# A change to a kernel

A Trainium2 kernel in raw Bass. Each change is traced through the code before it is run; then its result is given, and at the end why.

## The inputs

From the reference program:

~~~python
D_MODEL = 1024
BATCH = 1
SEQ = 256
DEPTH = 2
HEAD_DIM = 64
SB_HEADS = 8
DIFF_HEADS = 4
SB_WIDTH = SB_HEADS * HEAD_DIM
DIFF_QK_WIDTH = DIFF_HEADS * 2 * HEAD_DIM
DIFF_VDIM = 2 * HEAD_DIM
DIFF_WIDTH = DIFF_HEADS * DIFF_VDIM
MIX_WIDTH = SB_WIDTH + DIFF_WIDTH
QKV_WIDTH = 3 * SB_WIDTH + 2 * DIFF_QK_WIDTH + DIFF_WIDTH
SPLITS = [SB_WIDTH, 2 * SB_WIDTH, 3 * SB_WIDTH,
          3 * SB_WIDTH + DIFF_QK_WIDTH, 3 * SB_WIDTH + 2 * DIFF_QK_WIDTH]
Q_BLOCK = 128
N_BUCKETS = 32
MAX_DISTANCE = 128
D_FF_DENSE = 2816
N_EXPERTS = 8
TOP_K = 2
D_FF_EXPERT = 3584
MOE_BLOCK = 128
N_DENSE = (DEPTH + 1) // 2
N_MOE = DEPTH // 2
NORM_EPS = 1e-6
kernel_name = "hybrid_stickbreak_diffattn_moe"
_drawn_inputs = setup_inputs
def setup_inputs(seed: int = 0) -> dict:
    key = jax.random.key(seed)
    ks = jax.random.split(key, 24)
    f32 = jnp.float32
    nrm = lambda k, shape, s: jax.random.normal(k, shape, f32) * s
    gain = lambda k, shape: 1.0 + 0.02 * jax.random.normal(k, shape, f32)
    return {
        "x": jax.random.normal(ks[0], (BATCH, SEQ, D_MODEL), f32),
        "w_in": nrm(ks[1], (DEPTH, D_MODEL, QKV_WIDTH), D_MODEL ** -0.5),
        "w_out": nrm(ks[2], (DEPTH, MIX_WIDTH, D_MODEL), MIX_WIDTH ** -0.5),
        "attn_norm": gain(ks[3], (DEPTH, D_MODEL)),
        "ffn_norm": gain(ks[4], (DEPTH, D_MODEL)),
        "sb_out_norm": gain(ks[5], (DEPTH, HEAD_DIM)),
        "diff_subln": gain(ks[6], (DEPTH, DIFF_VDIM)),
        "lambda_q1": nrm(ks[7], (DEPTH, HEAD_DIM), 0.1),
        "lambda_k1": nrm(ks[8], (DEPTH, HEAD_DIM), 0.1),
        "lambda_q2": nrm(ks[9], (DEPTH, HEAD_DIM), 0.1),
        "lambda_k2": nrm(ks[10], (DEPTH, HEAD_DIM), 0.1),
        "rel_bias": nrm(ks[11], (N_BUCKETS, DIFF_HEADS), 0.5),
        "dense_w_gate": nrm(ks[12], (N_DENSE, D_MODEL, D_FF_DENSE), D_MODEL ** -0.5),
        "dense_w_up": nrm(ks[13], (N_DENSE, D_MODEL, D_FF_DENSE), D_MODEL ** -0.5),
        "dense_w_down": nrm(ks[14], (N_DENSE, D_FF_DENSE, D_MODEL), D_FF_DENSE ** -0.5),
        "router_w": nrm(ks[15], (N_MOE, D_MODEL, N_EXPERTS), D_MODEL ** -0.5),
        "expert_w_gate": nrm(ks[16], (N_MOE, N_EXPERTS, D_MODEL, D_FF_EXPERT), D_MODEL ** -0.5),
        "expert_w_up": nrm(ks[17], (N_MOE, N_EXPERTS, D_MODEL, D_FF_EXPERT), D_MODEL ** -0.5),
        "expert_w_down": nrm(ks[18], (N_MOE, N_EXPERTS, D_FF_EXPERT, D_MODEL), D_FF_EXPERT ** -0.5),
        "final_norm": gain(ks[19], (D_MODEL,)),
    }
def setup_inputs(seed=0):
    import zlib
    import numpy as np
    out = dict(_drawn_inputs(seed))
    spreads = {}
    factors = {'lambda_q2': 3.016, 'final_norm': 2.843}
    for name, (base, spread) in spreads.items():
        noise = np.random.default_rng([zlib.crc32(name.encode()), seed]).standard_normal(out[name].shape)
        drawn = base * np.exp(spread * noise) if base else spread * noise
        out[name] = __import__('jax').numpy.asarray(drawn.astype(out[name].dtype))
    for name, factor in factors.items():
        out[name] = (out[name] * factor).astype(out[name].dtype)
    return out
~~~

## The kernel

This version passes the check below. Parts that the changes do not touch are left out, as marked.

~~~python
from contextlib import ExitStack
import math
import numpy as np
import concourse.bass as bass
from concourse import mybir
F32 = mybir.dt.float32
F32R = mybir.dt.float32r
BF16 = mybir.dt.bfloat16
I32 = mybir.dt.int32
ALU = mybir.AluOpType
ACT = mybir.ActivationFunctionType
AX = mybir.AxisListType
P = 128
D = 1024
S = 256
TT = S // P
# ... lines 17 to 22 left out
FE = 3584
NE = 8
EPS = 1e-6
CH = 512
# ... lines 27 to 34 left out
E_CH = FE // CH
PROJ = 12
WOUT = 4
DENSE_GU = 4 * D_FULL + 2
# ... lines 39 to 46 left out
NOT_CHOSEN = 1000.0
# ... lines 48 to 51 left out
C_ID, C_NTRI, C_NONE, C_TRIS, C_ONE, C_IOTA = (P * i for i in range(6))
C_REV = 6 * P
C_E = C_REV + NE
C_LE = C_E + NE
# ... lines 56 to 89 left out
def build(nc, x, w_in, w_out, attn_norm, ffn_norm, sb_out_norm, diff_subln, lambda_q1, lambda_k1,
          lambda_q2, lambda_k2, rel_bias, dense_w_gate, dense_w_up, dense_w_down, router_w,
          expert_w_gate, expert_w_up, expert_w_down, final_norm, consts, out):
    with ExitStack() as ctx:
        def sb(name, shape, dt=F32, stack=ctx):
            return stack.enter_context(nc.sbuf_tensor(name, shape, dt))
        def sem(name):
            return ctx.enter_context(nc.semaphore(name))
# ... lines 98 to 101 left out
        hn = sb("hn", [P, TT, D])
# ... lines 103 to 113 left out
        ps = ctx.enter_context(nc.psum_tensor("ps", [P, 8, 512], F32))
# ... lines 115 to 117 left out
        with ExitStack() as phase:
# ... lines 119 to 136 left out
            with ExitStack() as early:
                lam_in = sb("lam_in", [P, 4, DEPTH, HD], F32, early)
                lam_pr = sb("lam_pr", [P, 2, DEPTH, HD], F32, early)
                lam_s = sb("lam_s", [P, 2, DEPTH], F32, early)
                lam_e = sb("lam_e", [P, 2, DEPTH], F32, early)
                lam_d = sb("lam_d", [P, DEPTH], F32, early)
                bkt = sb("bkt", [N_BUCKETS + 1, 384 + DF_HEADS], F32, early)
                vrow = sb("vrow", [DF_HEADS, 384], F32, early)
                flip = sb("flip", [P, P], F32, early)
            att = sp_("att", [P, 2, 2, ZW])
            wd = sp_("wd", [P, 2, S])
        with ExitStack() as phase:
            hT_hi = sb("hT_hi", [P, FT, S], F32R, phase)
            hT_lo = sb("hT_lo", [P, FT, S], F32R, phase)
            zero = sb("zero", [P, D], F32, phase)
        until_experts.close()
        with ExitStack() as phase:
            def se(name, shape, dt=F32):
                return sb(name, shape, dt, phase)
            xe_hi = se("xe_hi", [P, KT, P], F32R)
            xe_lo = se("xe_lo", [P, KT, P], F32R)
            with ExitStack() as first_block:
                rows3 = sb("rows3", [P, 3, TT, D], BF16, first_block)
                rest = sb("rest", [P, TT, D], F32, first_block)
            y_of = se("y_of", [P, 2, TT, D])
            ye_hi = se("ye_hi", [P, D], F32R)
            with ExitStack() as router:
                rT = sb("rT", [P, KT, S], F32, router)
            xrow = se("xrow", [P, D])
            yrow = se("yrow", [P, D])
# ... lines 167 to 174 stand in the diff
            rw = se("rw", [P, KT, NE])
            lgT = se("lgT", [NE, S])
            lg = se("lg", [P, TT, NE])
# ... lines 178 to 186 stand in the diff
            counts = se("counts", [P, 2, P], BF16)
            gg1, gg = se("gg1", [P, TT, NE]), se("gg", [P, TT, NE])
            pm1, posm0, posm = se("pm1", [P, TT, NE]), se("posm0", [P, TT, NE]), se("posm", [P, TT, NE])
            cnt = se("cnt", [P, NE])
            nb1, nb2, nbe = se("nb1", [P, NE]), se("nb2", [P, NE]), se("nbe", [P, NE])
# ... lines 192 to 209 left out
        x_rows = nc.dram_tensor("x_rows", (MAX_BLOCKS * P, D), F32, kind="Internal").ap()
        y_rows = nc.dram_tensor("y_rows", (MAX_BLOCKS * P, D), F32, kind="Internal").ap()
# ... lines 212 to 217 left out
        iota = cst[:, C_IOTA:C_IOTA + P]
        raw_in = [sem(f"raw_in{i}") for i in range(RAW)]
        hi_ready, lo_ready, piece_used = sem("hi_ready"), sem("lo_ready"), sem("piece_used")
        x_in = [sem("x_in0"), sem("x_in1")]
        cst_in, small_in, lam_ld, bkt_in = (sem(n) for n in ("cst_in", "small_in", "lam_ld", "bkt_in"))
        ident_in = sem("ident_in")
        rw_in = sem("rw_in")
        gain_first, gain_in = sem("gain_first"), sem("gain_in")
        x_done, tile0_done = [sem("x_done0"), sem("x_done1")], sem("tile0_done")
        eps_done, row_rstd_done = sem("eps_done"), sem("row_rstd_done")
        row_ss_done = sem("row_ss_done")
        ss_done, head_sums, head_rstd_done, sb_rows = (sem(n) for n in ("ss_done", "head_sums", "head_rstd_done", "sb_rows"))
        rows_done = [sem("rows_done0"), sem("rows_done1")]
        t_done, t_hi, t_lo = sem("t_done"), sem("t_hi"), sem("t_lo")
        proj_saved, proj_saved2 = sem("proj_saved"), sem("proj_saved2")
        z_done, absz_done, ln_done, sp_done, spm_done, tri_done, a_done, am_done, pv_done = (
            sem(n) for n in ("z_done", "absz_done", "ln_done", "sp_done", "spm_done", "tri_done", "a_done", "am_done", "pv_done"))
        z0_done, zd0_done, v_df_saved = sem("z0_done"), sem("zd0_done"), sem("v_df_saved")
        sbo_saved = sem("sbo_saved")
        zd_done, mx_done, e_done, w_done, wt_done, wt_saved, pvd_done = (
            sem(n) for n in ("zd_done", "mx_done", "e_done", "w_done", "wt_done", "wt_saved", "pvd_done"))
        lam_sum, lam_exp = sem("lam_sum"), sem("lam_exp")
        vrow_mm, vrow_done, scratch_done, bias_in = sem("vrow_mm"), sem("vrow_done"), sem("scratch_done"), sem("bias_in")
        bias_mm, bias_done = sem("bias_mm"), sem("bias_done")
        silu_done, hid_done, hT_hi_done, hT_lo_done = (
            sem(n) for n in ("silu_done", "hid_done", "hT_hi_done", "hT_lo_done"))
        rT_done, lg_done, gap_done, ge_done, chosen_done, pos_done, tab_done = (
            sem(n) for n in ("rT_done", "lg_done", "gap_done", "ge_done", "chosen_done", "pos_done", "tab_done"))
        lgT_done, lgT_saved = sem("lgT_done"), sem("lgT_saved")
        part_done, rest_done = sem("part_done"), sem("rest_done")
        ga_done, ga_hi, ga_lo = sem("ga_done"), sem("ga_hi"), sem("ga_lo")
        esilu_done, ehid_done, et_done, eh_hi, eh_lo = (
            sem(n) for n in ("esilu_done", "ehid_done", "et_done", "eh_hi", "eh_lo"))
        y_hi, y_lo = sem("y_hi"), sem("y_lo")
        sc_done = [sem("sc_done0"), sem("sc_done1")]
        hot_t, hot_saved, hot_ready, last_hot = (sem(n) for n in ("hot_t", "hot_saved", "hot_ready", "last_hot"))
        zero_set, zeroed, dest_done, x_sent, xrow_in = (
            sem(n) for n in ("zero_set", "zeroed", "dest_done", "x_sent", "xrow_in"))
        y_saved, y_sent, row_done, row_kept = (sem(n) for n in ("y_saved", "y_sent", "row_done", "row_kept"))
        y_got = [[sem(f"y_got{i}{t}") for t in range(TT)] for i in range(2)]
        out_rows, out_sent = sem("out_rows"), sem("out_sent")
        dve_chain, act_chain = sem("dve_chain"), sem("act_chain")
# ... lines 260 to 267 left out
        def halves(view, col):
            return [view[:, 4 * h:4 * h + 4, col:col + CH] for h in range(2)]
        sources = []
        for l in range(DEPTH):
            for u in range(PROJ // 2):
                sources += halves(win_v[l], u * CH)
            per_unit = [halves(wout_v[l], u * CH) for u in range(WOUT // 2)]
# ... lines 275 to 291 left out
        AT = {k: i for i, k in enumerate(ORDER)}
# ... lines 293 to 302 left out
        def split_lo(dve, n, b=None):
            dve.wait_ge(hi_ready, nth(n + 1, b))
            nc.vector.tensor_tensor(w_lo[:, n % SPL, :], raw[:, n % RAW, :],
                                    w_hi[:, n % SPL, :].bitcast(F32), ALU.subtract).then_inc(lo_ready, 1)
        block = ctx.enter_context(nc.Block())
        @block.sync
        def _(sp):
# ... lines 310 to 363 left out
            load_block(final, bass.ds(sp.value_load(ebi[0:1, bass.ds(final, 1)], min_val=0, max_val=NE - 1), 1),
                       last_block=True)
            for t in range(TT):
                sp.wait_ge(out_rows, t + 1)
                sp.dma_start(out[0, t * P:t * P + P, :], hn[:, t, :]).then_inc(out_sent, 16)
            sp.wait_ge(out_sent, 16 * TT)
        @block.gpsimd
        def _(pool):
            norms = [attn_norm[0], ffn_norm[0], attn_norm[1], ffn_norm[1], final_norm]
            def load_gain(m):
                pool.wait_ge(rows_done[1], [None, 1, 3, 4, 6][m])
# ... lines 375 to 379 left out
            def causal(tile, parity):
                for h in range(2):
                    v = tile[:, parity, h].rearrange("p (a q) -> p a q", q=P)[:, 0:3:2, :]
                    last = nc.gpsimd.affine_select(out=v, in_=v, compare_op=ALU.is_gt, fill=0.0, base=0,
                                                   pattern=[[0, 2], [1, P]], channel_multiplier=-1)
                return last
            for l in range(DEPTH):
# ... lines 387 to 396 left out
                for t in range(TT):
                    h = hn[:, t, 0:HALF].rearrange("p (h d) -> p h d", d=HD)
                    nc.gpsimd.tensor_tensor(h, h, g_sb[:, l, :].unsqueeze(1).to_broadcast([P, SB_HEADS, HD]),
                                            ALU.mult).then_inc(sb_rows, 1)
                if l == 0:
                    load_gain(2)
                    nc.gpsimd.memset(zero[:], 0.0).then_inc(zero_set, 1)
                    load_gain(3)
            pool.wait_ge(piece_used, MOE0)
            pool.dma_start(rw[:], router_w[0].rearrange("(k p) e -> p k e", p=P)).then_inc(rw_in, 16)
            for t in range(TT):
                pool.wait_ge(rows_done[t], 6)
                nc.gpsimd.tensor_copy(rows3[:, 0, t], hn[:, t]).then_inc(part_done, 1)
            pool.wait_ge(part_done, TT + 1)
            nc.gpsimd.tensor_tensor(rows3[:, 2], rest[:], rows3[:, 1], ALU.subtract).then_inc(rest_done, 1)
            load_gain(4)
            pool.wait_ge(zeroed, 32 * MAX_BLOCKS)
            pool.wait_ge(dest_done, 1)
            for i in range(2):
                for t in range(TT):
                    pool.indirect_dma_start(x_rows, bass.IndirectOffsetOnAxis(ap=dest_i[:, i, t:t + 1], axis=0),
                                            hn[:, t, :], None).then_inc(x_sent, 16)
# ... lines 419 to 422 left out
            nc.gpsimd.tensor_tensor(row_at[:], dest[:], inside[:], ALU.mult).then_inc(row_kept, 1)
# ... lines 424 to 431 left out
        def _(pe):
            def mm3(o, s_hi, s_lo, m_hi, m_lo, start, stop):
                pe.matmul(o, s_hi, m_hi, start=start, stop=False, skip_group_check=True)
                pe.matmul(o, s_hi, m_lo, start=False, stop=False, skip_group_check=True)
                return pe.matmul(o, s_lo, m_hi, start=False, stop=stop, skip_group_check=True)
# ... lines 437 to 439 left out
            def columns_out(n, bank, half, k_tiles=4, width=CH):
                hi, lo = piece(n)
# ... lines 442 to 449 left out
            def rows_out(n, bank, half, ends=False):
                hi, lo = piece(n)
# ... lines 452 to 460 left out
            def turn_rows(r, banks=range(4)):
                for t in range(TT):
                    if len(banks) == 4:
                        pe.wait_ge(rows_done[t], r + 1)
# ... lines 465 to 471 left out
            for l in range(DEPTH):
# ... lines 473 to 491 left out
                def add_stays(g):
                    pe.wait_ge(spm_done, PAIRS * l + g + 1)
                    for m in range(2):
                        bank = ps[:, (4, 2)[g % 2] + m, :]
                        pe.matmul(bank[:, 0:ZW], neg_tri, spl[:, g % 2, m, :], start=False, stop=False, skip_group_check=True)
                        last = pe.matmul(bank[:, P:S], neg_one, spl[:, g % 2, m, S:ZW], start=False, stop=True,
                                         skip_group_check=True)
# ... lines 499 to 593 left out
                for t in range(TT):
                    pe.wait_ge(rows_done[t], 3 * l + 2)
# ... lines 596 to 600 left out
                if l == 0:
# ... lines 602 to 616 left out
                    for i in range(DENSE_DN):
                        hi, lo = piece(PROJ + WOUT + DENSE_GU + i)
                        if i % 2 == 0:
                            pe.wait_ge(hT_lo_done, i // 2 + 1)
                        for t in range(TT):
                            for f in range(2):
                                ff = 2 * i + f
                                for c in range(2):
                                    at = f * D + c * CH
                                    last = mm3(ps[:, 2 * t + c, :], hT_hi[:, ff, t * P:t * P + P], hT_lo[:, ff, t * P:t * P + P],
                                               hi[:, at:at + CH], lo[:, at:at + CH], start=(ff == 0), stop=(ff == FT - 1))
# ... lines 628 to 632 left out
                pe.wait_ge(rT_done, k // 2 + 1)
                last = pe.matmul(ps[0:NE, 0, 0:S], rw[:, k, :], rT[:, k, :], start=(k == 0), stop=(k == KT - 1))
            last.then_inc(lgT_done, 1)
            pe.wait_ge(lgT_saved, 1)
            for t in range(TT):
                last = pe.transpose(ps[:, 2, t * NE:t * NE + NE], lgT[:, t * P:t * P + P], ident[0:NE, 0:NE])
            last.then_inc(lg_done, 1)
            pe.wait_ge(chosen_done, 1)
            pe.matmul(ps[:, 1, 0:NE], counts[:, 0, :], chosen[:, 0, :], start=True, stop=True, skip_group_check=True)
            pe.matmul(ps[:, 1, NE:2 * NE], counts[:, 0, :], chosen[:, 1, :], start=True, stop=False, skip_group_check=True)
            pe.matmul(ps[:, 1, NE:2 * NE], counts[:, 1, :], chosen[:, 0, :], start=False, stop=True, skip_group_check=True)
            pe.matmul(ps[:, 1, 2 * NE:3 * NE], counts[:, 1, :], chosen[:, 0, :], start=True, stop=False, skip_group_check=True)
            pe.matmul(ps[:, 1, 2 * NE:3 * NE], counts[:, 1, :], chosen[:, 1, :], start=False, stop=True,
                      skip_group_check=True).then_inc(pos_done, 1)
            def turn_gathered(b):
                pe.wait_ge(xrow_in, b * 16 + 16)
                for j in range(2):
                    for q in range(4):
                        k = 4 * j + q
                        last = pe.transpose(ps[:, 1 + 2 * j, q * P:q * P + P], xrow[:, k * P:k * P + P], ident)
                    last.then_inc(ga_done, 1)
            def gather():
                pe.wait_ge(hot_ready, 1)
                for j in range(2):
                    for q in range(4):
                        k = 4 * j + q
                        for t in range(TT):
                            for part in range(3):
                                last = pe.matmul(ps[:, 1 + 2 * j, q * P:q * P + P], rows3[:, part, t, k * P:k * P + P],
                                                 onehot[:, t, :], start=(t == 0 and part == 0), stop=(t == 1 and part == 2),
                                                 skip_group_check=True)
                    last.then_inc(ga_done, 1)
            def scatter(t, bank=6):
                for c in range(2):
                    for part in (ye_hi, ye_lo):
                        last = pe.matmul(ps[:, bank + c, :], onehotT[:, t, :], part[:, c * CH:c * CH + CH],
                                         start=(part is ye_hi), stop=(part is ye_lo), skip_group_check=True)
                last.then_inc(sc_done[t], 1)
            def expert_block(b, first, last_block=False):
                def expert_in(kind, c, half):
                    n = MOE0 + AT[(kind, c, half)]
                    hi, lo = piece(n, b)
# ... lines 675 to 677 left out
                    for k in range(4):
                        kk = 4 * half + k
                        last = mm3(ps[:, bank, :], xe_hi[:, kk, :], xe_lo[:, kk, :], hi[:, k * CH:k * CH + CH],
                                   lo[:, k * CH:k * CH + CH], start=(kk == 0), stop=(kk == KT - 1))
                    last.then_inc(piece_used, 1)
                def turn_hidden(c):
                    pe.wait_ge(ehid_done, b * E_CH + c + 1)
                    for f in range(4):
                        last = pe.transpose(ps[:, 7, f * P:f * P + P], hid[:, c % 2, f * P:f * P + P], ident)
                    last.then_inc(et_done, 1)
                def expert_down(c, half):
                    hi, lo = piece(MOE0 + AT[("down", c, half)], b)
                    if half == 0:
                        pe.wait_ge(eh_lo, b * E_CH + c + 1)
                    for f in range(2):
# ... lines 693 to 706 stand in the diff
                        for t in range(TT):
                            last = pe.transpose(ps[:, 6, t * P:t * P + P], hot32[:, t, :], ident)
                        last.then_inc(hot_t, 1)
                    if c == E_CH - 1 and not last_block:
                        turn_gathered(b)
                    if c < E_CH:
                        expert_in("up", c, 0)
                        expert_in("up", c, 1)
                    if c == 1 and not first:
# ... lines 716 to 721 stand in the diff
            expert_block(0, True)
            pe.wait_ge(tab_done, 1)
            final = pe.value_load(nbi[0:1, 0:1], min_val=3, max_val=MAX_BLOCKS - 1)
            with pe.Fori(1, final) as b:
                expert_block(b, False)
            expert_block(final, False, last_block=True)
            pe.wait_ge(y_lo, 1)
# ... lines 729 to 732 left out
        def _(act):
# ... lines 734 to 736 left out
            def link(ins):
                steps[0] += 1
                ins.then_inc(act_chain, 1)
                act.wait_ge(act_chain, steps[0])
            def copy(dst, src, scale=1.0):
                return nc.scalar.activation(dst, src, ACT.Copy, scale=scale)
            def both(banks):
                return banks.rearrange("p a s -> p (a s)")
# ... lines 745 to 747 left out
            def row_norms(m):
                for t in range(TT):
# ... lines 750 to 754 left out
                    nc.scalar.activation(hn[:, t, :], xs[:, t, :], ACT.Square, accum_out=row_ss[:, one]).then_inc(row_ss_done, 1)
                    act.wait_ge(row_ss_done, TT * m + t + 1)
                    inverse_root(row_rstd[:, one], row_ln[:, one], row_ss[:, one], D).then_inc(row_rstd_done, 1)
            def turned(r, banks=range(4)):
                for j in banks:
                    act.wait_ge(t_done, 4 * r + j + 1)
                    dst, done = (rT, rT_done) if r == 5 else (aT_hi, t_hi)
                    copy(both(dst[:, 2 * j:2 * j + 2, :]), ps[:, 4 + j, :]).then_inc(done, 1)
            nc.scalar.preload_act_table_set("natural_log_exp_and_others")
            for l in range(DEPTH):
# ... lines 765 to 787 left out
                copy(both(qk_sb[:, 0:4, :]), both(ps[:, 0:2, :]), HD ** -0.5).then_inc(proj_saved, 1)
# ... lines 789 to 796 left out
                copy(both(v_sb[:]), both(ps[:, 0:2, :])).then_inc(proj_saved, 1)
# ... lines 798 to 802 left out
                copy(both(qk_df[:, 0:4, :]), both(ps[:, 0:2, :]), HD ** -0.5).then_inc(proj_saved, 1)
# ... lines 804 to 807 left out
                copy(both(qk_df[:, 4:8, :]), both(ps[:, 0:2, :])).then_inc(proj_saved, 1)
# ... lines 809 to 822 left out
                nc.scalar.activation(sq, both(ps[:, 6:8, :]), ACT.Square).then_inc(ss_done, 1)
                for i in range(2, STEPS + 3):
# ... lines 825 to 829 left out
                    if j >= 0:
                        act.wait_ge(wt_done, STEPS * l + j + 1)
                        copy(wT[:, j % 2, 0:P * (j % 2 + 1)], ps[:, 2 + j % 2, 0:P * (j % 2 + 1)]).then_inc(wt_saved, 1)
# ... lines 833 to 837 left out
                nc.scalar.activation(sq, both(ps[:, 6:8, :]), ACT.Square).then_inc(ss_done, 1)
# ... lines 839 to 847 left out
                if l == 0:
                    for n in range(D_FULL + 1):
# ... lines 850 to 857 left out
                        width = D_REST * TT if last_chunk else 2 * CH
                        act.wait_ge(piece_used, min(g + 4, PROJ + WOUT + DENSE_GU))
                        h = hn[:, n % 2, 0:width]
                        nc.scalar.activation(h, both(ps[:, bank:bank + 2, :])[:, 0:width], ACT.Silu).then_inc(silu_done, 1)
                        if last_chunk:
                            split_hi(act, PROJ + WOUT + DENSE_GU + 2)
                        act.wait_ge(hid_done, n + 1)
                        copy(both(hT_hi[:, 4 * n:4 * n + width // S, :]), h).then_inc(hT_hi_done, 1)
                    for i in range(PROJ + WOUT + DENSE_GU + 3, LAYER1 + 2):
                        split_hi(act, i)
                    nc.scalar.preload_act_table_set("natural_log_exp_and_others")
            act.wait_ge(rest_done, 1)
            copy(rows3[:, 1], rest[:]).then_inc(part_done, 1)
            act.wait_ge(gap_done, 1)
            nc.scalar.activation(ed[:], dm[:], ACT.Exp).then_inc(ge_done, 1)
            nc.scalar.preload_act_table(ACT.Silu)
            def gathered(count):
                for j in range(2):
                    act.wait_ge(ga_done, (count - 1) * 2 + j + 1)
                    copy(both(xe_hi[:, 4 * j:4 * j + 4, :]), ps[:, 1 + 2 * j, :]).then_inc(ga_hi, 1)
            def output_hi(b):
                act.wait_ge(piece_used, nth(MOE0, b))
                copy(ye_hi[:], both(ps[:, 4:6, :])).then_inc(y_hi, 1)
            def output_rows(b):
                act.wait_ge(piece_used, nth(MOE0, b))
                copy(yrow[:], both(ps[:, 4:6, :])).then_inc(y_saved, 1)
            def expert_block(b, first, last_block=False):
# ... lines 885 to 890 left out
                for c in range(E_CH + 1):
                    if c < E_CH:
# ... lines 893 to 899 left out
                    if 2 <= c < E_CH:
                        hi_of("gate", c, 1)
                    if c < E_CH:
                        hi_of("up", c, 0)
# ... lines 904 to 917 stand in the diff
            final = act.value_load(nbi[0:1, 0:1], min_val=3, max_val=MAX_BLOCKS - 1)
            with act.Fori(1, final) as b:
                expert_block(b, False)
            expert_block(final, False, last_block=True)
# ... lines 922 to 926 left out
        def _(dve):
            steps = [0]
            def link(ins):
                steps[0] += 1
                ins.then_inc(dve_chain, 1)
                dve.wait_ge(dve_chain, steps[0])
            V = nc.vector
            def both(banks):
                return banks.rearrange("p a s -> p (a s)")
            def mean_square(v, sums, size):
                return V.tensor_scalar(v, sums, 1.0 / size, EPS, ALU.mult, ALU.add)
            def refine(fine, y, v, tmp):
                link(V.scalar_tensor_tensor(out=tmp, in0=y, scalar=-0.5, in1=y, op0=ALU.mult, op1=ALU.mult))
                link(V.tensor_tensor(fine, tmp, v, ALU.mult))
                link(V.scalar_tensor_tensor(out=fine, in0=fine, scalar=1.5, in1=y, op0=ALU.add, op1=ALU.mult))
            def normalise(m, t):
# ... lines 943 to 949 left out
                V.scalar_tensor_tensor(out=hn[:, t, :], in0=xs[:, t, :], scalar=row_fine[:, t:t + 1],
                                       in1=gain[:], op0=ALU.mult, op1=ALU.mult).then_inc(
                                           out_rows if m == 4 else rows_done[t], 1)
            def turned(r, banks=range(4)):
                for j in banks:
                    dve.wait_ge(t_hi, 4 * r + j + 1)
                    V.tensor_tensor(both(aT_lo[:, 2 * j:2 * j + 2, :]), ps[:, 4 + j, :],
                                    both(aT_hi[:, 2 * j:2 * j + 2, :]).bitcast(F32), ALU.subtract).then_inc(t_lo, 1)
            V.memset(eps[:], EPS).then_inc(eps_done, 1)
            for l in range(DEPTH):
# ... lines 960 to 973 left out
                def softplus(g):
                    dve.wait_ge(ln_done, PAIRS * l + g + 1)
                    bank = (4, 2)[g % 2]
                    V.scalar_tensor_tensor(out=spl[:, g % 2], in0=ps[:, bank:bank + 2, 0:ZW], scalar=0.0, in1=ab[:, g % 2],
                                           op0=ALU.max, op1=ALU.add).then_inc(sp_done, 1)
                if l == 0:
                    dve.wait_ge(lam_ld, 16 * 4)
                    link(V.tensor_tensor(lam_pr[:], lam_in[:, 0:2], lam_in[:, 2:4], ALU.mult))
                    V.tensor_reduce(lam_s[:], lam_pr[:], AX.X, ALU.add).then_inc(lam_sum, 1)
# ... lines 983 to 988 left out
                V.tensor_copy(both(qk_sb[:, 4:8, :]), both(ps[:, 2:4, :])).then_inc(proj_saved2, 1)
# ... lines 990 to 999 left out
                if l == 0:
                    dve.wait_ge(bias_mm, 1)
                    V.tensor_copy(bias[:].rearrange("p h k -> p (h k)"), both(ps[:, 6:8, :])).then_inc(bias_done, 1)
# ... lines 1003 to 1014 left out
                def scores(s):
# ... lines 1016 to 1021 left out
                    V.tensor_reduce(mx[:, s % 3, :], z, AX.X, ALU.max, negate=True).then_inc(mx_done, 1)
                def weigh(s):
# ... lines 1024 to 1030 left out
                    V.scalar_tensor_tensor(out=wd[:, s % 2, 0:n_k], in0=zb[:, s % 4, 1, 0:n_k], scalar=coef[:, s % 3, :],
                                           in1=zb[:, s % 4, 0, 0:n_k], op0=ALU.mult, op1=ALU.add).then_inc(w_done, 1)
# ... lines 1033 to 1038 left out
                V.tensor_copy(both(v_df[:]), both(ps[:, 0:2, :])).then_inc(v_df_saved, 1)
# ... lines 1040 to 1044 left out
                for i in range(2, STEPS + 2):
# ... lines 1046 to 1048 left out
                    if i == 2:
                        dve.wait_ge(ss_done, 2 * l + 1)
                        V.tensor_reduce(head_ss[:], sq.rearrange("p (a d) -> p a d", d=HD), AX.X, ALU.add).then_inc(head_sums, 1)
# ... lines 1052 to 1066 left out
                V.tensor_tensor(head_ss[:, 0:8], head_ss[:, 8:16], r0s[:].rearrange("p t h -> p (t h)"), ALU.mult).then_inc(head_sums, 1)
# ... lines 1068 to 1076 left out
                for t in range(TT):
                    V.tensor_tensor(rows(HALF, t, DF_HEADS), rows(HALF, t, DF_HEADS),
                                    g_df[:, l, :].unsqueeze(1).to_broadcast([P, DF_HEADS, 2 * HD]), ALU.mult).then_inc(rows_done[t], 1)
# ... lines 1080 to 1086 left out
                for t in range(TT):
# ... lines 1088 to 1092 left out
                    V.tensor_tensor(xv, xv, ps[:, 2 + t, :], ALU.add).then_inc(x_done[t], 1)
                for t in range(TT):
                    normalise(2 * l + 1, t)
                if l == 0:
# ... lines 1097 to 1099 left out
                    for n in range(D_FULL + 1):
# ... lines 1101 to 1108 left out
                        width = D_REST * TT if last_chunk else 2 * CH
                        dve.wait_ge(silu_done, n + 1)
                        h = hn[:, n % 2, 0:width]
                        V.tensor_tensor(h, h, both(ps[:, bank:bank + 2, :])[:, 0:width], ALU.mult).then_inc(hid_done, 1)
# ... lines 1113 to 1115 left out
                        V.tensor_tensor(both(hT_lo[:, 4 * n:4 * n + width // S, :]), h,
                                        both(hT_hi[:, 4 * n:4 * n + width // S, :]).bitcast(F32),
                                        ALU.subtract).then_inc(hT_lo_done, 1)
                    for i in range(PROJ + WOUT + DENSE_GU + 3, LAYER1 + 1):
                        split_lo(dve, i)
                    for t in range(TT):
                        if t == 0:
                            dve.wait_ge(tile0_done, 2)
                        else:
                            dve.wait_ge(piece_used, LAYER1)
                        V.tensor_tensor(xs[:, t, :], xs[:, t, :], both(ps[:, 2 * t:2 * t + 2, :]), ALU.add).then_inc(x_done[t], 1)
                    for t in range(TT):
                        normalise(2, t)
            V.tensor_copy(counts[:].rearrange("p a k -> p (a k)"), cst[:, C_TRIS:C_TRIS + 2 * P])
            split_lo(dve, MOE0 + 1)
            dve.wait_ge(part_done, TT)
            V.tensor_tensor(rest[:], hn[:], rows3[:, 0], ALU.subtract).then_inc(rest_done, 1)
            def row(a, width=NE):
                return cst[:, a:a + width]
            def over_e(a):
                return a.unsqueeze(2).to_broadcast([P, TT, NE])
            dve.wait_ge(lgT_done, 1)
# ... lines 1138 to 1162 stand in the diff
                link(V.tensor_scalar(dn[:], ed[:], 1.0, None, ALU.add))
                link(V.reciprocal(g1[:], dn[:]))
                link(V.tensor_tensor(g2[:], ed[:], g1[:], ALU.mult))
                link(V.tensor_tensor(gg1[:], oh1[:], over_e(g1[:]), ALU.mult))
                link(V.tensor_tensor(gg[:], oh2[:], over_e(g2[:]), ALU.mult))
                link(V.tensor_tensor(gg[:], gg[:], gg1[:], ALU.add))
                link(V.tensor_scalar(nb1[:], cnt[:], 0.0, None, ALU.is_gt))
                link(V.memset(nb1[:, 0:1], 1.0))
                link(V.tensor_scalar(nb2[:], cnt[:], float(P), None, ALU.is_gt))
                link(V.tensor_tensor(nbe[:], nb1[:], nb2[:], ALU.add))
            def block_list():
                link(V.tensor_tensor(le8[:], cst[:, C_LE:C_LE + NE * NE].rearrange("p (j e) -> p j e", e=NE),
                                     nbe[:].unsqueeze(1).to_broadcast([P, NE, NE]), ALU.mult))
                link(V.tensor_reduce(ends[:], le8[:], AX.X, ALU.add))
                ends_b = ends[:].unsqueeze(1).to_broadcast([P, TAB, NE])
                link(V.tensor_tensor(cmpb[:], ends_b, row(C_B, TAB).unsqueeze(2).to_broadcast([P, TAB, NE]), ALU.is_le))
                link(V.tensor_reduce(eb[:], cmpb[:], AX.X, ALU.add))
                link(V.tensor_tensor(stb[:], cmpb[:], ends_b, ALU.mult))
                link(V.tensor_reduce(start[:], stb[:], AX.X, ALU.max))
                link(V.tensor_tensor(local[:], row(C_B, TAB), start[:], ALU.subtract))
                link(V.tensor_tensor(cm[:], row(C_E).unsqueeze(1).to_broadcast([P, TAB, NE]),
                                     eb[:].unsqueeze(2).to_broadcast([P, TAB, NE]), ALU.is_equal))
                link(V.tensor_scalar(ebi[:], eb[:], float(NE - 1), None, ALU.min))
                V.tensor_scalar(nbi[:], ends[:, NE - 1:NE], -1.0, None, ALU.add).then_inc(tab_done, 1)
            def destinations():
                link(V.tensor_tensor(first_row[:], ends[:], nbe[:], ALU.subtract))
# ... lines 1189 to 1194 left out
            def rows_before_last():
# ... lines 1196 to 1198 left out
                V.tensor_tensor(g_in[:, 1], g2[:], inside[:, 1], ALU.mult).then_inc(row_done, 1)
# ... lines 1200 to 1210 left out
            def gathered(halves_before):
                for j in range(2):
                    dve.wait_ge(ga_hi, halves_before + j + 1)
                    V.tensor_tensor(both(xe_lo[:, 4 * j:4 * j + 4, :]), ps[:, 1 + 2 * j, :],
                                    both(xe_hi[:, 4 * j:4 * j + 4, :]).bitcast(F32), ALU.subtract).then_inc(ga_lo, 1)
            def output_lo():
                dve.wait_ge(y_hi, 1)
                V.tensor_tensor(ye_lo[:], both(ps[:, 4:6, :]), ye_hi[:].bitcast(F32), ALU.subtract).then_inc(y_lo, 1)
            def add_back(b, t, bank=6):
                dve.wait_ge(sc_done[t], 1)
                return V.scalar_tensor_tensor(out=xs[:, t, :], in0=both(ps[:, bank:bank + 2, :]),
                                              scalar=gate[:, t, bass.ds(b - 1, 1)], in1=xs[:, t, :], op0=ALU.mult, op1=ALU.add)
            def expert_block(b, first, last_block=False):
# ... lines 1224 to 1226 left out
                for c in range(E_CH + 1):
                    if c < E_CH:
# ... lines 1229 to 1231 left out
                    if c > 0:
                        dve.wait_ge(esilu_done, b * E_CH + c)
                        V.tensor_tensor(hid[:, (c - 1) % 2, :], sil[:, (c - 1) % 2, :], ps[:, 2 + (c - 1) % 2, :],
                                        ALU.mult).then_inc(ehid_done, 1)
                    if 2 <= c < E_CH:
                        lo_of("gate", c, 1)
                    if c < E_CH:
                        lo_of("up", c, 0)
# ... lines 1240 to 1250 stand in the diff
                        last.then_inc(last_hot, 1)
                    if c == 2 and last_block:
                        dve.wait_ge(hot_t, 1)
                        V.tensor_copy(onehotT[:].rearrange("p t s -> p (t s)"), ps[:, 6, 0:TT * P]).then_inc(hot_saved, 1)
# ... lines 1255 to 1264 left out
                    if last_block and c in (4, 5):
                        for t in range(TT):
                            add_rows(c - 4, t)
                    if 0 < c < E_CH:
# ... lines 1269 to 1274 stand in the diff
            final = dve.value_load(nbi[0:1, 0:1], min_val=3, max_val=MAX_BLOCKS - 1)
            with dve.Fori(1, final) as b:
                expert_block(b, False)
            expert_block(final, False, last_block=True)
# ... lines 1279 to 1287 left out
def kernel(**inputs):
# ... lines 1289 to 1294 left out
    out = nc.dram_tensor("out_x", (1, S, D), F32, kind="ExternalOutput").ap()
# ... lines 1296 to 1298 left out
~~~

## The check

Each version is built for the chip and then run in the instruction-level simulator with its race detector on. The run must end, and the outputs must be finite and agree with the reference within bounds. A version can fail by a data race, a semaphore race, a deadlock, NaN or inf, wrong values, a read of memory that it has not written, or a refusal by the build. The simulator fills memory that was never written with NaN and refuses most reads of bytes that still belong to an earlier tile.

## Change 1, to the kernel above

~~~diff
--- before.py
+++ after.py
@@ -167,8 +167,8 @@
             onehot = se("onehot", [P, TT, P], BF16)
             hot32 = se("hot32", [P, TT, P])
             onehotT = se("onehotT", [P, TT, P], F32R)
-            he_hi = se("he_hi", [P, 4, P], F32R)
-            he_lo = se("he_lo", [P, 4, P], F32R)
+            he_hi = se("he_hi", [P, 2, 4, P], F32R)
+            he_lo = se("he_lo", [P, 2, 4, P], F32R)
             ye_lo = se("ye_lo", [P, D], F32R)
             sil = se("sil", [P, 2, CH])
             hid = se("hid", [P, 2, CH])
@@ -178,9 +178,8 @@
             lg2 = se("lg2", [P, TT, NE])
             m1 = se("m1", [P, TT])
             m2 = se("m2", [P, TT])
-            eq1, rk1, oh1 = se("eq1", [P, TT, NE]), se("rk1", [P, TT, NE]), se("oh1", [P, TT, NE])
-            eq2, rk2, oh2 = se("eq2", [P, TT, NE]), se("rk2", [P, TT, NE]), se("oh2", [P, TT, NE])
-            r1, r2 = se("r1", [P, TT]), se("r2", [P, TT])
+            ahead = se("ahead", [P, TT, NE, 2, NE])
+            rank, taken, oh1, oh2 = (se(n, [P, TT, NE]) for n in ("rank", "taken", "oh1", "oh2"))
             dm, ed, dn = se("dm", [P, TT]), se("ed", [P, TT]), se("dn", [P, TT])
             g1, g2 = se("g1", [P, TT]), se("g2", [P, TT])
             chosen = se("chosen", [P, TT, NE], BF16)
@@ -693,14 +692,14 @@
                         ff = 2 * half + f
                         for o in range(2):
                             at = f * D + o * CH
-                            last = mm3(ps[:, 4 + o, :], he_hi[:, ff, :], he_lo[:, ff, :], hi[:, at:at + CH], lo[:, at:at + CH],
+                            last = mm3(ps[:, 4 + o, :], he_hi[:, c % 2, ff, :], he_lo[:, c % 2, ff, :], hi[:, at:at + CH], lo[:, at:at + CH],
                                        start=(c == 0 and ff == 0), stop=(c == E_CH - 1 and ff == 3))
                     last.then_inc(piece_used, 1)
                 for c in range(E_CH + 1):
                     if c < E_CH:
                         expert_in("gate", c, 0)
                         expert_in("gate", c, 1)
-                    if c > 0:
+                    if 0 < c < E_CH:
                         turn_hidden(c - 1)
                     if c == 2 and last_block:
                         pe.wait_ge(last_hot, 1)
@@ -716,6 +715,8 @@
                         pe.wait_ge(y_saved, b)
                     if c > 0:
                         expert_down(c - 1, 0)
+                        if c == E_CH - 1:
+                            turn_hidden(c)
                         expert_down(c - 1, 1)
             pe.wait_ge(rest_done, 2)
             gather()
@@ -904,14 +905,14 @@
                         hi_of("up", c, 1)
                     else:
                         hi_of("down", c - 1, 0)
-                        if not last_block:
-                            gathered(b + 2)
                     if c > 0:
                         act.wait_ge(et_done, b * E_CH + c)
-                        copy(both(he_hi[:]), ps[:, 7, :]).then_inc(eh_hi, 1)
+                        copy(both(he_hi[:, (c - 1) % 2]), ps[:, 7, :]).then_inc(eh_hi, 1)
                         if c < E_CH:
                             hi_of("down", c - 1, 0)
                         hi_of("down", c - 1, 1)
+                    if c == E_CH and not last_block:
+                        gathered(b + 2)
             gathered(1)
             expert_block(0, True)
             act.wait_ge(tab_done, 1)
@@ -1138,25 +1139,31 @@
             V.tensor_copy(lgT[:], ps[0:NE, 0, 0:S]).then_inc(lgT_saved, 1)
             dve.wait_ge(lg_done, 1)
             link(V.tensor_copy(lg[:].rearrange("p t e -> p (t e)"), ps[:, 2, 0:TT * NE]))
-            rev = row(C_REV).unsqueeze(1).to_broadcast([P, TT, NE])
-            for lgs, m, eq, rk, r, oh in ((lg, m1, eq1, rk1, r1, oh1), (lg2, m2, eq2, rk2, r2, oh2)):
-                link(V.tensor_reduce(m[:], lgs[:], AX.X, ALU.max))
-                link(V.tensor_tensor(eq[:], lgs[:], over_e(m[:]), ALU.is_equal))
-                link(V.tensor_tensor(rk[:], eq[:], rev, ALU.mult))
-                link(V.tensor_reduce(r[:], rk[:], AX.X, ALU.max))
-                link(V.tensor_tensor(oh[:], rk[:], over_e(r[:]), ALU.is_equal))
-                if lgs is lg:
-                    link(V.scalar_tensor_tensor(out=lg2[:], in0=oh1[:], scalar=-3.0e38, in1=lg[:], op0=ALU.mult, op1=ALU.add))
-            V.tensor_tensor(chosen[:], oh1[:], oh2[:], ALU.add).then_inc(chosen_done, 1)
+            others = lg[:].unsqueeze(2).to_broadcast([P, TT, NE, NE])
+            own = lg[:].unsqueeze(3).to_broadcast([P, TT, NE, NE])
+            V.tensor_tensor(ahead[:, :, :, 0, :], others, own, ALU.is_gt)
+            link(V.tensor_tensor(ahead[:, :, :, 1, :], others, own, ALU.is_equal))
+            upto = row(C_LE, NE * NE).rearrange("p (j e) -> p j e", e=NE)
+            link(V.tensor_tensor(ahead[:, :, :, 1, :], ahead[:, :, :, 1, :],
+                                 upto.unsqueeze(1).to_broadcast([P, TT, NE, NE]), ALU.mult))
+            link(V.tensor_reduce(rank[:], ahead[:].rearrange("p t e a j -> p t e (a j)"), AX.X, ALU.add))
+            V.tensor_scalar(chosen[:], rank[:], 2.0, None, ALU.is_le).then_inc(chosen_done, 1)
+            V.tensor_scalar(taken[:], rank[:], 2.0, None, ALU.is_le)
+            V.tensor_scalar(oh1[:], rank[:], 1.0, None, ALU.is_equal)
+            link(V.tensor_scalar(oh2[:], rank[:], 2.0, None, ALU.is_equal))
+            link(V.tensor_reduce(m1[:], lg[:], AX.X, ALU.max))
+            link(V.tensor_tensor(lg2[:], lg[:], oh2[:], ALU.mult))
+            link(V.tensor_reduce(m2[:], lg2[:], AX.X, ALU.add))
             V.tensor_tensor(dm[:], m2[:], m1[:], ALU.subtract).then_inc(gap_done, 1)
             dve.wait_ge(pos_done, 1)
+            for t in range(TT):
+                last = V.tensor_scalar(onehot[:, t, :], iota, ps[:, 1, t * NE:t * NE + 1], taken[:, t, 0:1],
+                                       ALU.is_equal, ALU.mult)
+            last.then_inc(hot_ready, 1)
             link(V.tensor_scalar(posm0[:].rearrange("p t e -> p (t e)"), ps[:, 1, 0:TT * NE], NOT_CHOSEN, None, ALU.add))
             link(V.tensor_tensor(pm1[:], posm0[:], chosen[:], ALU.mult))
             link(V.tensor_scalar(posm[:], pm1[:], -NOT_CHOSEN, None, ALU.add))
             link(V.tensor_copy(cnt[:], ps[:, 1, TT * NE:TT * NE + NE]))
-            for t in range(TT):
-                last = V.tensor_scalar(onehot[:, t, :], iota, posm[:, t, 0:1], None, ALU.is_equal)
-            last.then_inc(hot_ready, 1)
             split_lo(dve, MOE0 + 2)
             def gates():
                 dve.wait_ge(ge_done, 1)
@@ -1240,11 +1247,10 @@
                         lo_of("up", c, 1)
                     else:
                         lo_of("down", c - 1, 0)
-                        if not last_block:
-                            gathered(b * 2 + 2)
                     if c > 0:
                         dve.wait_ge(eh_hi, b * E_CH + c)
-                        V.tensor_tensor(both(he_lo[:]), ps[:, 7, :], both(he_hi[:]).bitcast(F32), ALU.subtract).then_inc(eh_lo, 1)
+                        V.tensor_tensor(both(he_lo[:, (c - 1) % 2]), ps[:, 7, :], both(he_hi[:, (c - 1) % 2]).bitcast(F32),
+                                        ALU.subtract).then_inc(eh_lo, 1)
                     if c == 0 and last_block:
                         for t in range(TT):
                             last = V.tensor_scalar(hot32[:, t, :], iota, sel[:, t, bass.ds(b, 1)], None, ALU.is_equal)
@@ -1269,6 +1275,8 @@
                         lo_of("down", c - 1, 0)
                     if c > 0:
                         lo_of("down", c - 1, 1)
+                    if c == E_CH and not last_block:
+                        gathered(b * 2 + 2)
             gathered(0)
             expert_block(0, True)
             dve.wait_ge(tab_done, 1)
~~~

### Trace

1. Hunks in order.
 (a) `he_hi`, `he_lo` go from `[P, 4, P]` to `[P, 2, 4, P]`, F32R.
 (b) `eq1, rk1, eq2, rk2, r1, r2` go; `ahead` `[P, TT, NE, 2, NE]`, `rank`, `taken` come; `oh1, oh2` stay.
 (c) PE `expert_down` reads `he_*[:, c % 2, ff, :]`; `turn_hidden(c - 1)` now runs for 0 < c < E_CH only.
 (d) PE at c = E_CH - 1 runs `turn_hidden(c)` between the two halves of `expert_down(c - 1)`. Touches bank 7, `ehid_done`, `et_done`.
 (e) ACT writes `he_hi[:, (c - 1) % 2]`; `gathered(b + 2)` moves to the end of the c = E_CH trip.
 (f) DVE routing is rewritten from ranks; `onehot` is built from `ps[:, 1]` and `taken`, and `hot_ready` is incremented ahead of `posm0`, `pm1`, `posm`, `cnt`.
 (g) DVE writes `he_lo[:, (c - 1) % 2]`; (h) DVE `gathered(b * 2 + 2)` moves to the end of the trip.

2. Space for (a), (b). Each `he` tensor grows by 4*128*4 = 2048 bytes a partition, 4096 together. `ahead` takes 2*8*2*8*4 = 1024 bytes; the removed tensors are a few hundred. The total cannot be formed, because many allocations are left out. Nothing printed shows an overflow.

3. The slot and order of the hidden turns. E_CH = 3584/512 = 7. Trip c = 1: `turn_hidden(0)`, `he` slot 0, `expert_down(0, ...)` reads 0 % 2 = 0. Trip c = 4: `turn_hidden(3)`, slot 1, `expert_down(3)` reads slot 1. Trip c = 6: `turn_hidden(5)`, then `expert_down(5, 0)`, `turn_hidden(6)`, `expert_down(5, 1)`. Trip c = 7: `expert_down(6, 0)` and `(6, 1)` read slot 0. Turns 0 to 6 occur once each, so `et_done` gains 7 per block, which matches `b * E_CH + c`.
 Is bank 7 overwritten by turn 6 before DVE finished `he_lo` of chunk 5? `expert_down(5, 0)` waits `eh_lo >= b*7 + 6`, which is that subtraction's own increment, and it follows ACT's copy through `eh_hi`. PE issues turn 6 after that wait. Slot 0, rewritten for chunk 6, was last read by `expert_down(4, 1)`, issued before turn 6. The second slot is needed because `expert_down(5, 1)` still reads slot 1, and the code provides it. Closed.

4. Does `turn_hidden(6)` deadlock? It waits `ehid_done >= b*7 + 7`. DVE makes that at c = 7 after `dve.wait_ge(esilu_done, b * E_CH + c)`. Before it, at c = 6, DVE does `lo_of("down", 5, 1)`, needing ACT's `hi_of("down", c - 1, 1)` of the same trip. That split needs ring slots freed by earlier pieces; `expert_down(5, 0)` has already incremented `piece_used` before turn 6. The ring depth SPL and the silu lines are left out, but nothing printed waits on `expert_down(5, 1)` before `ehid_done`. No cycle is visible.

5. The moved `gathered`. PE's `turn_gathered(b)` at c = 6 fills banks 1 and 3 and increments `ga_done`; ACT and DVE now drain them after the `down` splits of chunk 6. Those splits depend on `expert_down`, and no printed PE wait in the same block needs `ga_hi` or `ga_lo`. The counts, `(count - 1) * 2 + j + 1` and `b * 2 + 2 + j + 1`, are unchanged. `xe_hi` is rewritten later than before, so the matmuls reading it are no nearer. Closed on the printed lines.

6. The rank arithmetic. `others[t, e, j] = lg[t, j]`, `own[t, e, j] = lg[t, e]`. `block_list` uses `C_LE` as (j, e) and sums over e to make `ends[j]`, so row j is 1 for e <= j. Here, row e is 1 for j <= e: a tie counts lower indices and the entry itself. Hence the top entry has rank 1 and the second rank 2, ties to the lower index. `oh1`, `oh2`, `taken` and `chosen` follow; `m2` sums `lg*oh2`, the second logit. Every byte of `ahead` is written (a = 0 and a = 1) before the reduce. Values are right.

7. Operands there. `ahead[:, :, :, 1, :]` has partition plus three free dimensions at most; the Trainium skill describes an operand as a start and a 4-D set of steps and counts, with partitions from dim 0, which these keep. The reduce over `(a j)` is 16 contiguous elements.
 The first `ahead` write has no semaphore; the second is linked and the reduce follows that wait. Is the first one finished? The skill states that ScalarE and VectorE queues are strict FIFO, and a later Vector instruction does not start until the earlier pipe empties unless it is not held. The pair is covered by the wait on the second; the same holds for `taken` and `oh1` before the linked `oh2`.

8. The `onehot` instruction: `iota` from SBUF, first scalar `ps[:, 1, t*8:t*8+1]` in PSUM, second `taken[:, t, 0:1]`. Both scalars are F32, which satisfies the one-dtype rule for two pointer scalars; a pointer scalar in PSUM is named by the skill and does not count as a tensor input. Result (iota == position) * taken equals the old test on `posm`, where unchosen tokens held -1000. `taken` is settled by the linked instructions before it. Values hold.

9. What does the early `hot_ready` release? PE runs `pe.wait_ge(rest_done, 2)` and `gather()`, whose first line is `pe.wait_ge(hot_ready, 1)`. With j = 0, q = 0 it writes `ps[:, 1 + 2 * j, q * P:q * P + P]`, which is bank 1, columns 0 to 127, with `start=True`.
 After the increment DVE still has `V.tensor_scalar(posm0..., ps[:, 1, 0:TT * NE], ...)`, bank 1 columns 0 to 15, and, two linked instructions later, `V.tensor_copy(cnt[:], ps[:, 1, TT * NE:TT * NE + NE])`, columns 16 to 23.
 Before the change these reads were issued and linked ahead of `hot_ready`, so the wait covered them.

10. Does another wait order them? `rest_done` counts DVE's `rest` subtraction and Pool's `rows3[:, 2]`; both depend on `part_done` and on work before the router, not on `cnt`. `pos_done` goes the other way, PE to DVE. The gather operands `rows3` and `onehot` are complete by then. Nothing in `gather()` waits for a DVE instruction after `onehot`. The suspicion stands: PE's writes and DVE's two reads hit the same bytes of bank 1 unordered, on all partitions. The skill says a TensorE write and a VectorE read in one bank and quadrant collide with an error, and that colliding reads mostly return wrong data. `cnt` also sets the block counts, so an overwritten value could propagate.

11. Weighing. The rank logic, the double `he` slot and the reordered turns close. The space total is open but small in growth. The missing order on bank 1 exists on every schedule, though whether the values break depends on timing. The forecast is a data race between `gather()` on PE and the `posm0`/`cnt` reads on DVE, reported by the race detector.

Verdict before the run: it fails with a data race (chance of passing: 5 in 100).

### Result

The version failed with a data race.

~~~text
PsumBankConflict: PSUM bank conflict (core 0): PE WRITE(ps) and the earlier DVE READ(ps) both use PSUM bank 1, partitions 0-31, and nothing orders them: the earlier instruction is DVE instruction #316 and engine PE is only synchronized with DVE instructions through #315.
Prior Instruction I-8052 : DVE TensorScalarPtr out=[dt.float32@posm0_set:[[16, 128], [1, 16]]] in=[dt.float32@ps_set+512:[[4096, 128], [1, 16]], 1000] op0=AluOpType.add reverse0=False op1=AluOpType.bypass reverse1=False apply_transpose=False is_tensor_scalar_addr=False is_scalar_tensor_tensor=False is_tensor_tensor_scan=False negate_second_output=False  update:S[dve_chain]++1
Current Instruction I-4049 :  PE Matmult wait:S[hot_ready]>=1 out=[dt.float32@ps_set+512:[[4096, 128], [1, 128]]] in=[dt.bfloat16@onehot_set:[[256, 128], [1, 128]], dt.bfloat16@rows3_set:[[6144, 128], [1, 128]]] start_tensor_calc=True stop_tensor_calc=False tile_size=(128, 128) tile_position=(0, 0) 
~~~

## Trying a fix

Steps 9 and 10 found this fault: DVE instruction #316 is the `posm0` read of `ps_set+512`, bank 1, unordered with `gather()`'s matmul behind `hot_ready` through #315. A repair must release `hot_ready` after both bank-1 reads, including the later `cnt` copy.

~~~diff
--- before.py
+++ after.py
@@ -1157,12 +1157,12 @@
             V.tensor_tensor(dm[:], m2[:], m1[:], ALU.subtract).then_inc(gap_done, 1)
             dve.wait_ge(pos_done, 1)
+            V.tensor_scalar(posm0[:].rearrange("p t e -> p (t e)"), ps[:, 1, 0:TT * NE], NOT_CHOSEN, None, ALU.add)
+            link(V.tensor_copy(cnt[:], ps[:, 1, TT * NE:TT * NE + NE]))
             for t in range(TT):
                 last = V.tensor_scalar(onehot[:, t, :], iota, ps[:, 1, t * NE:t * NE + 1], taken[:, t, 0:1],
                                        ALU.is_equal, ALU.mult)
             last.then_inc(hot_ready, 1)
-            link(V.tensor_scalar(posm0[:].rearrange("p t e -> p (t e)"), ps[:, 1, 0:TT * NE], NOT_CHOSEN, None, ALU.add))
             link(V.tensor_tensor(pm1[:], posm0[:], chosen[:], ALU.mult))
             link(V.tensor_scalar(posm[:], pm1[:], -NOT_CHOSEN, None, ALU.add))
-            link(V.tensor_copy(cnt[:], ps[:, 1, TT * NE:TT * NE + NE]))
             split_lo(dve, MOE0 + 2)
             def gates():
~~~

All DVE reads of bank 1 for routing now precede or belong to the `onehot` instructions, so `hot_ready` covers them. The wait on the `cnt` link also covers `posm0` before `pm1` reads it, and `pm1` and `posm` still follow the release. No space is added. The remaining risk is a hidden fault in the expert blocks: `turn_hidden(6)` and the later `gathered` rest on left-out ring and silu lines, but no cycle is visible. Chance of passing: 85 in 100.

The patched version passed the check.

The pass confirms that `hot_ready` now covers both bank 1 reads; the patched version was not run on a chip. It cures the fault. The one-hot gives up its place ahead of `posm0` and `cnt`, and keeps its place ahead of `pm1` and `posm`. "A repair must release" is too strong: a second semaphore, incremented by the `cnt` copy and waited for on PE before `gather()`, would order the reads too. The forecast on rings rested on left-out lines.

## Why change 1 failed

The deciding rule, from the Trainium skill's page on PSUM and the message alike, is that PE and DVE accesses to one bank and quadrant need an order. Before the change the `posm0` and `cnt` reads were linked ahead of `onehot`, so the wait on `hot_ready` covered them.

A chip could be harmed: that page reports `PSUM_COLLISION` and mostly wrong data for colliding reads, and a `cnt` read that comes after the first matmul's write would take gathered values (not run).

The trace in hindsight. The forecast was right. Steps 9 and 10 decided it and hold. One count is loose: step 9 puts `cnt` "two linked instructions later", but it is the third after `posm0`, with `pm1` and `posm` between. Step 6 inferred the contents of `C_LE`. Steps 2, 4 and 5 rested on left-out lines (space total, ring and block waits). Step 7 sets the emptying of the pipe beside the wait on the second write; the skill warns that the DRAIN does not make a same-engine read-after-write safe, so only the wait, which the step also names, carries that point. The patched version keeps the rank logic, the second `he` slot, `turn_hidden(6)` and the moved `gathered` as they were, and it passes the whole check, so none of these hid a second fault that the check reports.

To carry over. When a semaphore increment is moved earlier on one engine, list that engine's reads and writes that now follow it. Then check whether anything that the waiting engine does behind the wait conflicts with them, in the same bytes or in the same PSUM bank and quadrant, with no other order between the two.
